# A change to a kernel

A Trainium2 kernel in Tile for eight cores. Each change is traced through the code before it is run; then its result is given, and at the end why.

## The inputs

From the reference program:

~~~python
D_MODEL = 1024
BATCH = 1
SEQ = 2048
DEPTH = 1
MEM_LEN = 256
ATT_WIDTH = D_MODEL // 2
HEAD_DIM = 64
N_ATT_HEADS = ATT_WIDTH // HEAD_DIM
CONV_WIDTH = D_MODEL - ATT_WIDTH
CONV_K = 3
DILATED_PATTERNS = ((128, 1), (512, 4), (2048, 16))
N_MEM_HEADS = 4
MEM_HEAD_DIM = D_MODEL // N_MEM_HEADS
D_FF = 4 * D_MODEL
NORM_EPS = 1e-6
NEG_INF = -1e30
IN_COLS = 3 * ATT_WIDTH + 3 * CONV_WIDTH
kernel_name = "hybrid_dilated_attn_shortconv_block"
_drawn_inputs = setup_float32
def setup_float32(seed: int = 0) -> dict:
    key = jax.random.key(0)
    ks = jax.random.split(key, 17)
    f32 = jnp.float32
    def dense(k, fan_in, shape, gain=1.0):
        return jax.random.normal(k, shape, f32) * (gain * fan_in ** -0.5)
    def gain(k, n):
        return 1.0 + 0.02 * jax.random.normal(k, (n,), f32)
    return {
        "x": jax.random.normal(ks[0], (BATCH, SEQ, D_MODEL), f32),
        "mem": jax.random.normal(ks[1], (BATCH, MEM_LEN, D_MODEL), f32),
        "g_mix": gain(ks[2], D_MODEL),
        "w_in": dense(ks[3], D_MODEL, (D_MODEL, IN_COLS)),
        "conv_w": dense(ks[4], CONV_K, (CONV_K, CONV_WIDTH)),
        "g_attn_out": gain(ks[5], ATT_WIDTH),
        "g_conv_out": gain(ks[6], CONV_WIDTH),
        "w_out": dense(ks[7], D_MODEL, (D_MODEL, D_MODEL), 0.5),
        "g_xattn": gain(ks[8], D_MODEL),
        "g_mem": gain(ks[9], D_MODEL),
        "w_q_mem": dense(ks[10], D_MODEL, (D_MODEL, D_MODEL)),
        "w_kv_mem": dense(ks[11], D_MODEL, (D_MODEL, 2 * D_MODEL)),
        "w_o_mem": dense(ks[12], D_MODEL, (D_MODEL, D_MODEL), 0.5),
        "g_mlp": gain(ks[13], D_MODEL),
        "w_up": dense(ks[14], D_MODEL, (D_MODEL, D_FF)),
        "w_down": dense(ks[15], D_FF, (D_FF, D_MODEL), 0.5),
        "g_final": gain(ks[16], D_MODEL),
    }
def setup_float32(seed=0):
    import zlib
    import numpy as np
    out = dict(_drawn_inputs(seed))
    spreads = {}
    factors = {'g_mix': 3.424,
     'g_attn_out': 8.0,
     'g_conv_out': 8.0,
     'g_xattn': 8.0,
     'g_mem': 8.0,
     'g_mlp': 4.941,
     'g_final': 2.866}
    for name, (base, spread) in spreads.items():
        noise = np.random.default_rng([zlib.crc32(name.encode()), seed]).standard_normal(out[name].shape)
        drawn = base * np.exp(spread * noise) if base else spread * noise
        out[name] = __import__('jax').numpy.asarray(drawn.astype(out[name].dtype))
    for name, factor in factors.items():
        out[name] = (out[name] * factor).astype(out[name].dtype)
    return out
def setup_inputs():
    return {k: jnp.asarray(v).astype(jnp.bfloat16) for k, v in setup_float32(0).items()}
~~~

## The kernel

This version passes the check below. Parts that the changes do not touch are left out, as marked.

~~~python
import concourse.bass as bass
from concourse import mybir
from concourse.libnrt import PhysicalAddress
from concourse.replica_groups import get_dma_mask_from_physical, logical_to_physical_core_id
bf = mybir.dt.bfloat16
f32 = mybir.dt.float32
hf = mybir.dt.float16
PRE = 1.0 / 16
LN16 = 2.772588722239781
LN8 = 2.0794415416798357
A = mybir.ActivationFunctionType
Op = mybir.AluOpType
AX = mybir.AxisListType
CORES = ("core_a", "core_b", "hbm")
GROUPS = [list(range(8))]
EPS = 1e-6
NEG = -1e30
BIG = 3e38
KB = 1024
def to_root(tc, cc, sems, dsts, srcs):
    for arm in tc.SwitchCoreId([mybir.EngineType.Pool], n=256):
        rank = arm.logical % 8
# ... lines 23 to 37 left out
def input_shard_spec():
    return {"x": (None, CORES, None), "w_kv_mem": (None, CORES)}
def kernel(tc, ins, outs):
    nc = tc.nc
    V, S, G = nc.vector, nc.scalar, nc.gpsimd
    with (
        tc.sbuf_pool(name="wp", bufs=1) as wp,
        tc.sbuf_pool(name="el", bufs=1) as el,
        tc.sbuf_pool(name="sb", bufs=1) as sb,
        tc.psum_pool(name="mm", bufs=4) as pm,
        tc.psum_pool(name="oo", bufs=2) as pa,
        tc.psum_pool(name="cv", bufs=2) as pc,
        tc.tile_pool(name="dr", bufs=1, space=bass.MemoryType.DRAM) as dr,
    ):
        def mmt(shape=(128, 512), dt=f32):
            return pm.tile(list(shape), dt, name="mm", tag="mm")
        def att(shape=(128, 512), dt=f32):
            return pa.tile(list(shape), dt, name="oo", tag="oo")
        def cvt(shape=(128, 512), dt=f32):
            return pc.tile(list(shape), dt, name="cv", tag="cv")
        def gate(dma, inst):
            tc.add_manual_dep(dma.ins, inst.ins.name,
                              mybir.DependencyInfo(mybir.DependencyClass.Sync, mybir.DependencyReason.DATA),
                              reason="pace")
        def bc(r, n):
            return r.unsqueeze(1).to_broadcast([r.shape[0], n, r.shape[1]])
        class Ordered:
            on = False
            def matmul(self, *a, **k):
                i = nc.tensor.matmul(*a, **k)
                return tc.keep_in_program_order(i) if self.on else i
            def transpose(self, *a, **k):
                i = nc.tensor.transpose(*a, **k)
                return tc.keep_in_program_order(i) if self.on else i
        T = Ordered()
        class Pinned:
            def __init__(self, engine):
                self.engine = engine
            def __getattr__(self, name):
                return lambda *a, **k: tc.keep_in_program_order(getattr(self.engine, name)(*a, **k))
        D, C = Pinned(V), Pinned(S)
        ko = tc.keep_in_program_order
        S.preload_act_table_set("natural_log_exp_and_others")
        xn = [el.tile([128, 1024], bf, name=f"xn{t}", offset=t * 2 * KB) for t in range(2)]
        gmx = sb.tile([8, 128], bf, name="gmx")
        gst = sb.tile([40, 128], bf, name="gst")
        ga = sb.tile([128, 4], bf, name="ga")
# ... lines 85 to 87 left out
        def load_win(g, deps=(None, None), n=2):
            w = wp.tile([128, 8, 512], bf, name=f"win{g}", offset=g * 8 * KB)
            m = 8 // n
            for h in range(n):
                d = nc.sync.dma_start(out=w[:, h * m:(h + 1) * m, :],
                                      in_=ins["w_in"].rearrange("(k p) n -> p k n", p=128)[:, h * m:(h + 1) * m, g * 512:(g + 1) * 512])
                if deps[h * 2 // n] is not None:
                    gate(d, deps[h * 2 // n])
            return w
# ... lines 97 to 103 left out
        mn = [el.tile([128, 1024], bf, name=f"mn{t}", offset=(4 + t * 2) * KB) for t in range(2)]
        win.append(load_win(2, n=4))
        wkv = wp.tile([128, 8, 256], bf, name="wkv", offset=20 * KB)
        ident = sb.tile([128, 128], bf, name="ident")
        G.memset(ident[:], 0.0)
        G.affine_select(out=ident[:], in_=ident[:], pattern=[[-1, 128]], compare_op=Op.not_equal,
                        fill=1.0, base=0, channel_multiplier=1)
        ones = sb.tile([128, 128], bf, name="ones")
        V.memset(ones[:], 1.0)
        wrm = sb.tile([128, 512], bf, name="wrm")
        V.memset(wrm[:], 0.0)
        epsc = sb.tile([128, 1], f32, name="epsc")
        V.memset(epsc[:], EPS)
        ln16 = sb.tile([128, 3], f32, name="ln16")
# ... lines 118 to 120 left out
        identh = sb.tile([128, 128], hf, name="identh")
# ... lines 122 to 125 left out
        mb = sb.tile([128, 256], f32, name="mb")
        G.memset(mb[:], 0.0)
        G.affine_select(out=mb[:, 0:128], in_=mb[:, 0:128], pattern=[[1, 128]],
                        compare_op=Op.is_ge, fill=NEG, base=0, channel_multiplier=-1)
        G.affine_select(out=mb[:, 128:256], in_=mb[:, 128:256], pattern=[[-1, 128]],
                        compare_op=Op.is_ge, fill=NEG, base=0, channel_multiplier=1)
        mb3 = sb.tile([128, 4, 128], bf, name="mb3")
        G.memset(mb3[:], 0.0)
        G.affine_select(out=mb3[:], in_=mb3[:], pattern=[[0, 4], [-1, 128]],
                        compare_op=Op.is_ge, fill=NEG, base=0, channel_multiplier=1)
        em = sb.tile([128, 2, 256], bf, name="em")
        G.memset(em[:], BIG)
        G.affine_select(out=em[:, :, 0:128], in_=em[:, :, 0:128], pattern=[[0, 2], [1, 128]],
                        compare_op=Op.is_ge, fill=0.0, base=0, channel_multiplier=-1)
        G.affine_select(out=em[:, :, 128:256], in_=em[:, :, 128:256], pattern=[[0, 2], [-1, 128]],
                        compare_op=Op.is_ge, fill=0.0, base=0, channel_multiplier=1)
        um = sb.tile([128, 4], bf, name="um")
        G.memset(um[:], 1.0)
        G.affine_select(out=um[:], in_=um[:], pattern=[[-32, 4]], compare_op=Op.is_ge, fill=0.0,
                        base=0, channel_multiplier=1)
        G.affine_select(out=um[:], in_=um[:], pattern=[[32, 4]], compare_op=Op.is_ge, fill=0.0,
                        base=31, channel_multiplier=-1)
        hs = sb.tile([8, 128], hf, name="hs")
        G.memset(hs[:], 1.0)
        G.affine_select(out=hs[:], in_=hs[:], pattern=[[1, 128]], compare_op=Op.is_ge, fill=0.0,
                        base=0, channel_multiplier=-16)
        G.affine_select(out=hs[:], in_=hs[:], pattern=[[-1, 128]], compare_op=Op.is_ge, fill=0.0,
                        base=15, channel_multiplier=16)
        hsT = sb.tile([128, 8], bf, name="hsT")
        G.memset(hsT[:], 1.0)
        G.affine_select(out=hsT[:], in_=hsT[:], pattern=[[-16, 8]], compare_op=Op.is_ge, fill=0.0,
                        base=0, channel_multiplier=1)
        G.affine_select(out=hsT[:], in_=hsT[:], pattern=[[16, 8]], compare_op=Op.is_ge, fill=0.0,
                        base=15, channel_multiplier=-1)
        hm = sb.tile([128, 8, 2], f32, name="hm")
        V.memset(hm[:], 1.0)
        V.memset(hm[:, 0:1, :], 0.0)
        qa = wp.tile([128, 2048], hf, name="qa", offset=48 * KB)
        ka = wp.tile([128, 2048], hf, name="ka", offset=52 * KB)
        vT = wp.tile([64, 2048], hf, name="vT", offset=56 * KB)
        osr = wp.tile([65, 2048], hf, name="osr", offset=60 * KB)
        va = wp.tile([128, 3, 16, 65], hf, name="va", offset=112 * KB)
        kvall = wp.tile([128, 8, 2, 256], hf, name="kvall", offset=118 * KB + 256)
        R4 = qa[64:68, :].rearrange("p (n u j) -> p n u j", n=4, u=4)
        G.memset(qa[64:128, :], 0.0)
        gT = sb.tile([128, 48], f32, name="gT")
        tg = mmt((128, 1024), bf)
        T.transpose(tg[:, 0:8], gmx[:], ident[0:8, 0:8])
        V.tensor_scalar(gT[:, 0:8], tg[:, 0:8], PRE, None, op0=Op.mult)
        g_mix, g_xat, g_mlp, g_mem, g_cvo = (gT[:, 0:8], gT[:, 8:16], gT[:, 16:24], gT[:, 24:32], gT[:, 32:36])
        cw = gT[:, 36:48].rearrange("p (t c) -> p t c", t=3)
        def gb(g, a, b, n):
            return g[:, a:b].unsqueeze(2).to_broadcast([128, b - a, n])
        def rstd(name, sqt, nch, d, shape=256, pre=False, tag="rst"):
            ps = cvt()
            for k in range(nch):
                T.matmul(ps[:, 0:shape], ones[:], sqt[:, k, :], start=(k == 0), stop=(k == nch - 1))
            r = sb.tile([128, shape], f32, name=name, tag=tag, bufs=2 if tag == "rst" else 1)
            S.activation(r[:], ps[:, 0:shape], A.Ln, bias=epsc[:], scale=1.0 / d)
            if pre == 2:
                rq = sb.tile([128, shape], f32, name=name + "q")
                S.activation(rq[:], r[:], A.Exp, scale=-0.5, bias=ln16[:, 1:2])
                S.activation(r[:], r[:], A.Exp, scale=-0.5, bias=ln16[:, 0:1])
                return r, rq
            if pre:
                S.activation(r[:], r[:], A.Exp, scale=-0.5, bias=ln16[:, 0:1])
            else:
                S.activation(r[:], r[:], A.Exp, scale=-0.5)
            return r
        xg = sb.tile([128, 8, 258], hf, name="xg", tag="t1")
        junk = el.tile([128, 1024], bf, name="junk", offset=16 * KB)
        st = sb.tile([128, 4], f32, name="st")
        rt = sb.tile([128, 4], f32, name="rt")
        dgr = sb.tile([128, 2, 2, 128], hf, name="dgr")
        for t in range(2):
            S.activation(junk[:], xn[t][:], A.Square, accum_out=st[:, t:t + 1])
        S.activation(rt[:, 0:2], st[:, 0:2], A.Ln, bias=epsc[:], scale=1.0 / 1024)
        S.activation(rt[:, 0:2], rt[:, 0:2], A.Exp, scale=-0.5, bias=ln16[:, 0:1])
        xT = sb.tile([128, 8, 256], bf, name="xT", tag="t4")
        tps = [cvt((128, 2, 256), bf), att((128, 2, 256), bf), cvt((128, 2, 256), bf), att((128, 2, 256), bf)]
        for j in range(4):
# ... lines 207 to 212 left out
            else:
                for kk in range(2):
                    k = 2 * j + kk
                    S.activation(xg[:, k, 2:258], tps[j][:, kk, :], A.Copy, scale=g_mix[:, k:k + 1])
        for t in range(2):
            D.tensor_scalar(dgr[:, t, 0, :], identh[:], rt[:, t:t + 1], None, op0=Op.mult)
            D.scalar_tensor_tensor(dgr[:, t, 1, :], identh[:], rt[:, t:t + 1], dgr[:, t, 0, :], op0=Op.mult, op1=Op.subtract)
        for j in range(4):
            D.tensor_copy(xT[:, 2 * j:2 * j + 2, :], tps[j][:])
        bm = sb.tile([128, 32], bf, name="bm")
# ... lines 223 to 225 left out
        for n in (2, 4):
            q = 128 // n
            fb = sb.tile([128, q], f32, name=f"fb{n}")
            V.tensor_reduce(out=fb[:], in_=ident[:].rearrange("p (u v) -> p v u", u=n), axis=AX.X, op=Op.add)
            fold[n] = sb.tile([128, n, q], f32, name=f"fold{n}")
            V.tensor_copy(fold[n][:], bc(fb[:], n))
            fold[n] = fold[n][:].rearrange("p u v -> p (u v)")
        dg = sb.tile([128, 4, 128], hf, name="dg")
        V.memset(dg[64:68], 1.0)
        G.affine_select(out=dg[64:68], in_=dg[64:68], pattern=[[1, 4], [0, 128]], compare_op=Op.is_equal,
                        fill=0.0, base=0, channel_multiplier=-1)
        V.memset(ka[64:128, :], 1.0)
        V.memset(va[:, :, :, 64:65], 1.0)
        nmb = [sb.tile([128, 72], hf, name=f"nmb{i}") for i in range(2)]
        amb = [sb.tile([128, 4, 68], hf, name=f"amb{i}") for i in range(2)]
        for i in range(2):
            G.memset(nmb[i][:, 0:64], 0.0)
            G.memset(amb[i][:, :, 0:64], 0.0)
        n3 = sb.tile([128, 4, 128], hf, name="n3")
        hx = sb.tile([128, 8, 2], hf, name="hx")
        hall = sb.tile([128, 8, 8, 2], hf, name="hall")
        od = wp.tile([128, 4, 256], hf, name="od", offset=126 * KB + 256)
        dn = sb.tile([8, 256], hf, name="dn")
        col1 = tc.collective(replica_groups=GROUPS, shared_outs=[hall[:], qa[0:64, :], ka[0:64, :], vT[:], kvall[:], od[:], dn[:]], sems=6)
        cc = col1.__enter__()
        q1 = qa[:].rearrange("d (n p) -> d n p", n=16)
        k1 = ka[:].rearrange("d (n p) -> d n p", n=16)
        v1 = vT[:].rearrange("d (n p) -> d n p", n=16)
        q2 = qa[:].rearrange("d (n p r) -> d r n p", n=4, r=4)
        k2 = ka[:].rearrange("d (n p r) -> d r n p", n=4, r=4)
        v2 = vT[:].rearrange("d (n p r) -> d r n p", n=4, r=4)
        q3 = qa[:].rearrange("d (p r) -> d r p", r=16)
        k3 = ka[:].rearrange("d (p r) -> d r p", r=16)
        v3 = vT[:].rearrange("d (p r) -> d r p", r=16)
        emf = em[:].rearrange("p a b -> p (a b)")
        mjk = el.tile([128, 256], f32, name="mjk", offset=15 * KB)
        mx3 = sb.tile([128, 16], f32, name="mx3")
        nmx3 = sb.tile([128, 16], hf, name="nmx3")
        def widemax(t):
            ps = att((128, 4, 128))
            T.matmul(ps[:], ident[:], mb3[:], start=True, stop=False)
            for i in range(4):
                r = 4 * t + i
                T.matmul(ps[:, i, :], q3[:, r, :], k3[:, r, :], start=False, stop=(i == 3))
            tc.keep_in_program_order(V.tensor_reduce(out=mx3[:, 4 * t:4 * t + 4], in_=ps[:], axis=AX.X, op=Op.max))
            if t == 3:
                V.tensor_scalar(nmx3[:], mx3[:], -1.0, None, op0=Op.mult)
                for n in range(4):
                    nc.sync.dma_start(out=n3[64:68, n, :], in_=nmx3[32 * n:32 * n + 32, :])
        T.on = True
        dsts, pace = [qa, ka, vT], {}
        memT = sb.tile([128, 8, 256], hf, name="memT", tag="t5")
        mnh = sb.tile([128, 2, 1024], hf, name="mnh", tag="t2")
        def memory():
            for t in range(2):
                C.activation(junk[:], mn[t][:], A.Square, accum_out=st[:, 2 + t:3 + t])
                yield
            C.activation(rt[:, 2:4], st[:, 2:4], A.Ln, bias=epsc[:], scale=1.0 / 1024)
            C.activation(rt[:, 2:4], rt[:, 2:4], A.Exp, scale=-0.5)
            for t in range(2):
                C.activation(mnh[:, t, :], mn[t][:], A.Copy, scale=rt[:, 2 + t:3 + t])
                yield
            for j in range(4):
                tp = att((128, 2, 256), hf)
                for kk in range(2):
                    for t in range(2):
                        k = 2 * j + kk
                        T.transpose(tp[:, kk, t * 128:(t + 1) * 128], mnh[:, t, k * 128:(k + 1) * 128], identh[:])
                for kk in range(2):
                    k = 2 * j + kk
                    C.activation(memT[:, k, :], tp[:, kk, :], A.Copy, scale=g_mem[:, k:k + 1])
                yield
        pid = V.partition_id()
        r2e = sb.tile([128, 258], f32, name="r2e")
        V.tensor_copy(r2e[:, 0:2], hm[:, bass.ds(pid, 1), :].rearrange("p o t -> p (o t)"))
        for g in range(3):
            if g == 2:
                for i in range(2):
                    cc.wait_inc(cc.sems[i], inc, acquire=[dsts[i][:]])
                cc.wait_inc(cc.sems[3], inc, acquire=[hall[:]])
            sr = el.tile([128, 4, 256], hf, name=f"src{g}", offset=(8 + g * 2) * KB)
            ps = [mmt((128, 2, 256)) for _ in range(2)]
            for k in range(8):
                wv = win[g][:, k, :].rearrange("p (m c) -> p c m", c=4)
                for c in range(4):
                    pace[g, k] = T.matmul(ps[c // 2][:, c % 2, :], wv[:, c, :], xg[:, k, 2:258],
                             start=(k == 0 and c % 2 == 0), stop=(k == 7 and c % 2 == 1), skip_group_check=True)
                if g == 0 and k == 6:
                    pr = cvt()
                    for t in range(2):
                        for e in range(2):
                            T.matmul(pr[:, t * 128:(t + 1) * 128], ones[:], dgr[:, t, e, :], start=(e == 0), stop=(e == 1))
                    r1 = sb.tile([128, 256], f32, name="r1")
                    r1q = sb.tile([128, 256], f32, name="r1q")
                    ko(S.activation(r1q[:], pr[:, 0:256], A.Copy, scale=0.125))
                    ko(S.activation(r1[:], pr[:, 0:256], A.Copy))
                if g == 2 and k == 3:
                    V.tensor_tensor(r2e[:, 2:258], r1[:], r1[:], op=Op.mult)
                    tc.keep_in_program_order(V.tensor_copy(
                        xg[:, :, 0:2], hall[:, bass.ds((pid + 7) % 8, 1), :, :].rearrange("p o k t -> p (o k) t")))
            for j in range(2):
                D.tensor_tensor(sr[:, 2 * j:2 * j + 2, :], ps[j][:], bc((r1q if g == 0 else r1)[:], 2), op=Op.mult)
            inc = cc.remote_dma_broadcast_einops(
                dsts[g][0:64, :].rearrange("p (r t) -> p r t", r=8), sr[:],
                remote_sem=cc.sems[g], rearrange="R (S j) c t -> S (c j) R t")
            if g == 0:
                V.tensor_tensor(hx[:], xg[:, :, 256:258], bc(r1[:, 254:256], 8), op=Op.mult)
                cc.remote_dma_broadcast_einops(hall[:], hx[:], remote_sem=cc.sems[3], repeat="R p k t -> S p R k t")
            if g == 1:
# ... lines 335 to 337 left out
                gaf = sb.tile([128, 4], f32, name="gaf")
                V.tensor_copy(gaf[:], ga[:])
                V.tensor_scalar(gT[:, 8:24], gT[:, 8:24], PRE, None, op0=Op.mult)
        cc.wait_inc(cc.sems[2], inc, acquire=[vT[:]])
        w_cg = load_win(4, (pace[1, 2], pace[1, 2]), n=4)
        w_xc = load_win(5, (pace[2, 0], pace[2, 4]), n=4)
        for t in range(2):
            gate(nc.sync.dma_start(out=mn[t][:], in_=ins["mem"][0, t * 128:(t + 1) * 128, :]), pace[2, 7])
        W = {}
        def loads():
            w_bg = load_win(3, (pace["m"], pace["m"]))
            wout = wp.tile([128, 8, 1024], bf, name="wout", offset=64 * KB)
            gate(nc.sync.dma_start(out=wkv[:], in_=ins["w_kv_mem"].rearrange("(k p) n -> p k n", p=128)), pace["m"])
            gate(nc.sync.dma_start(out=wout[:, 4:8, :],
                                   in_=ins["w_out"][512:1024].rearrange("(c p) n -> p c n", p=128)), pace["m"])
            gate(nc.sync.dma_start(out=wout[:, 0:4, :],
                                   in_=ins["w_out"][0:512].rearrange("(m c) n -> m c n", c=4)), pace["m"])
            wqm = wp.tile([128, 8, 1024], bf, name="wqm", offset=80 * KB)
            wom = wp.tile([128, 8, 1024], bf, name="wom", offset=96 * KB)
            for w, nm_ in ((wqm, "w_q_mem"), (wom, "w_o_mem")):
                for h in range(4):
                    gate(nc.sync.dma_start(out=w[:, 2 * h:2 * h + 2, :],
                                           in_=ins[nm_].rearrange("(k p) n -> p k n", p=128)[:, 2 * h:2 * h + 2, :]), pace["m"])
            W.update(bg=w_bg, out=wout, qm=wqm, om=wom)
        o12 = wp.tile([65, 1536], f32, name="o12", offset=0)
        o3s = wp.tile([65, 512], f32, name="o3s", offset=6 * KB)
        def maxpass(n):
            mx = sb.tile([128, 8], f32, name="mx", tag="mx", bufs=2)
            jk = mjk
            for g in range(4):
# ... lines 368 to 384 left out
                if g < 3:
                    yield
            nmx, am = nmb[n % 2], amb[n % 2]
            D.tensor_scalar(nmx[:, 64:72], mx[:], -1.0, None, op0=Op.mult)
            D.tensor_tensor(am[:, :, 64:68], nmx[:, 68:72].unsqueeze(2).to_broadcast([128, 4, 4]),
                            um[:].unsqueeze(1).to_broadcast([128, 4, 4]), op=Op.mult)
            yield
            pt = mmt()
            T.matmul(pt[0:68, 0:128], nmx[:, 0:68], identh[:], start=True, stop=True)
# ... lines 394 to 396 left out
            nm = sb.tile([128, 128], hf, name="nm", tag="nm", bufs=2)
            D.tensor_tensor(nm[64:68, :], n3[64:68, n, :], pt[64:68, 0:128], op=Op.min)
            D.tensor_tensor(nm[64:68, :], nm[64:68, :], pt[64:68, 128:256], op=Op.min)
            D.tensor_tensor(R4[:, n], dg[64:68], bc(nm[64:68, :], 4), op=Op.mult)
            yield
        def exps(ps, width):
            pT = el.tile([128, 512], bf, name="pT", tag="pT", bufs=8, offset=0)
            C.activation(pT[:, 0:width], ps[:, 0:width], A.Exp)
            return pT
        def masks(pT, w, pool):
            if pool:
                G.affine_select(out=pT[:, 0:w].rearrange("p (a b) -> p a b", b=128)[:, 0::2, :],
                                in_=pT[:, 0:w].rearrange("p (a b) -> p a b", b=128)[:, 0::2, :],
                                pattern=[[0, (w // 128 + 1) // 2], [1, 128]], compare_op=Op.is_ge, fill=0.0, base=0,
                                channel_multiplier=-1)
                G.affine_select(out=pT[:, 0:w].rearrange("p (a b) -> p a b", b=128)[:, 1::2, :],
                                in_=pT[:, 0:w].rearrange("p (a b) -> p a b", b=128)[:, 1::2, :],
                                pattern=[[0, w // 256], [-1, 128]], compare_op=Op.is_ge, fill=0.0, base=0,
                                channel_multiplier=1)
            else:
                later.append(lambda: D.tensor_tensor(pT[:, 0:w], pT[:, 0:w], emf[:, 0:w], op=Op.min))
        def triangle(pT, pool):
            v = pT[:].rearrange("p (a b) -> p a b", a=4)
            if pool:
                G.affine_select(out=v, in_=v, pattern=[[0, 4], [1, 128]], compare_op=Op.is_ge, fill=0.0, base=0,
                                channel_multiplier=-1)
            else:
                later.append(lambda: D.tensor_tensor(v, v, em[:, 0:1, 0:128].to_broadcast([128, 4, 128]), op=Op.min))
        pending, later = [], []
        def flush(keep):
            while len(pending) > keep:
                pending.pop(0)()
        def span(n):
            st = {}
            def pv(dst, lhsT, rhs, last=False):
                if not st:
                    st["o"] = att()
                T.matmul(dst(st["o"]), lhsT, rhs, start="first" not in st, stop=last, skip_group_check=True)
                st["first"] = 1
            b0 = 4 * n
            def at(lo, w):
                return lambda o: o[0:65, lo:lo + w]
            def at2(r):
                return lambda o: o[0:65, :].rearrange("d (p r) -> d r p", r=4)[:, r, :]
# ... lines 441 to 445 left out
            def pvA():
                for i in range(2):
                    pv(at(i * 128, 256), va[:, 0, b0 + i, :], pA[:, i * 256:(i + 1) * 256])
            pending.append(pvA)
            yield
            psB = mmt()
            T.matmul(psB[:, 0:256], k1[:, b0 + 2, :], q1[:, b0 + 2:b0 + 4, :], start=True, stop=True)
# ... lines 453 to 459 left out
            def pvB():
                pv(at(256, 256), va[:, 0, b0 + 2, :], pB[:, 0:256])
                pv(at(384, 128), va[:, 0, b0 + 3, :], pB[:, 256:384])
                if n:
                    pv(at(0, 128), va[:, 0, b0 - 1, :], pB[:, 384:512])
            pending.append(pvB)
            yield
            def done():
                if n < 3:
                    C.activation(o12[:, n * 512:(n + 1) * 512], st["o"][0:65, :], A.Copy)
                else:
                    D.tensor_tensor(osr[:, 1536:2048], st["o"][0:65, :], o3s[:], op=Op.add)
            if n == 0:
# ... lines 473 to 477 left out
                def pvC():
                    for r in range(4):
                        pv(at2(r), va[:, 1, r, :], pT[:, r * 128:(r + 1) * 128], last=(r == 3))
                    done()
                pending.append(pvC)
                yield
            else:
                for h in range(2):
# ... lines 486 to 492 left out
                    def pvC(h=h, pT=pT):
                        for i in range(2):
                            r = 2 * h + i
                            pv(at2(r), va[:, 1, 4 * n + r, :], pT[:, i * 256:i * 256 + 128])
                            pv(at2(r), va[:, 1, 4 * n - 4 + r, :], pT[:, i * 256 + 128:i * 256 + 256], last=(r == 3))
                        if h == 1:
                            done()
                    pending.append(pvC)
                    yield
        def wide(t):
            ps = mmt()
            for i in range(4):
                r = 4 * t + i
                T.matmul(ps[:, i * 128:(i + 1) * 128], k3[:, r, :], q3[:, r, :], start=True, stop=True)
            pT = exps(ps, 512)
            triangle(pT, t % 2 == 1)
            def pvW():
                o3 = mmt((128, 4, 128))
                for i in range(4):
                    T.matmul(o3[0:65, i, :], va[:, 2, 4 * t + i, :], pT[:, i * 128:(i + 1) * 128], start=True, stop=True)
                D.tensor_tensor(osr[:].rearrange("d (p r) -> d r p", r=16)[:, 4 * t:4 * t + 4, 0:96], o3[0:65, :, 0:96],
                                o12[:].rearrange("d (p r) -> d r p", r=16)[:, 4 * t:4 * t + 4, 0:96], op=Op.add)
                C.activation(o3s[:].rearrange("d (p r) -> d r p", r=16)[:, 4 * t:4 * t + 4, :], o3[0:65, :, 96:128], A.Copy)
            pending.append(pvW)
        merged = sb.tile([128, 8, 256], hf, name="merged", tag="t3")
        cnv = el.tile([128, 4, 256], f32, name="cnv", offset=16 * KB)
        cgs = wp.tile([128, 4, 258], f32, name="cgs", offset=8 * KB)
        u = wp.tile([128, 4, 258], hf, name="u", offset=13 * KB)
        dgw = wp.tile([128, 4, 3, 128], bf, name="dgw", offset=16 * KB)
        for c in range(4):
            for tap in range(3):
                tc.keep_in_program_order(G.tensor_scalar(dgw[:, c, tap, :], ident[:], cw[:, tap, c:c + 1], None, op0=Op.mult))
        csq = sb.tile([128, 8, 256], bf, name="csq", tag="t2")
        def conv():
            for c in range(4):
                pcg = cvt()
                for k in range(8):
                    T.matmul(pcg[:, 0:258], w_cg[:, k, c * 128:(c + 1) * 128], xg[:, k, :], start=(k == 0), stop=(k == 7))
                    yield
                C.activation(cgs[:, c, :], pcg[:, 0:258], A.Copy)
            for c in range(4):
                pxc = cvt()
                for k in range(8):
                    T.matmul(pxc[:, 0:258], w_xc[:, k, c * 128:(c + 1) * 128], xg[:, k, :], start=(k == 0), stop=(k == 7))
                    yield
                D.tensor_tensor(cgs[:, c, :], pxc[:, 0:258], cgs[:, c, :], op=Op.mult)
                G.tensor_tensor(u[:, c, :], cgs[:, c, :], r2e[:], op=Op.mult)
            for c in range(4):
                pbg = cvt()
                for k in range(8):
                    T.matmul(pbg[:, 0:256], W["bg"][:, k, c * 128:(c + 1) * 128], xg[:, k, 2:258], start=(k == 0), stop=(k == 7))
                    yield
                for tap in range(3):
                    T.matmul(pbg[:, 256:512], dgw[:, c, tap, :], u[:, c, tap:tap + 256], start=(tap == 0), stop=(tap == 2))
                yield
                bgs = sb.tile([128, 256], f32, name="bgs", tag="ct", bufs=1)
                C.activation(bgs[:], pbg[:, 0:256], A.Copy)
                D.tensor_tensor(cnv[:, c, :], pbg[:, 256:512], bgs[:], op=Op.mult)
                (D if c == 3 else G).tensor_tensor(cnv[:, c, :], cnv[:, c, :], r1[:], op=Op.mult)
                C.activation(csq[:, c, :], cnv[:, c, :], A.Square)
            pkv = cvt((128, 2, 256))
            for a in range(2):
                for k in range(8):
                    T.matmul(pkv[:, a, :], wkv[:, k, a * 128:(a + 1) * 128], memT[:, k, :], start=(k == 0), stop=(k == 7))
                    yield
                    if (a, k) == (0, 6):
                        pk.append(rstd("rc", csq, 4, 512))
            pk.append(pkv)
        pk = []
        cgen = conv()
        def fill(x):
            for _ in range(x):
                next(cgen, None)
        def vparts():
            for p, vv in enumerate((v1, v2, v3)):
                tp = att((128, 16, 64), hf)
                for b in range(16):
                    src = vv[:, b, :] if p != 1 else vv[:, b % 4, b // 4, :]
                    T.transpose(tp[:, b, :], src, identh[0:64, 0:64])
                C.activation(va[:, p, :, 0:64], tp[:], A.Copy)
                yield
        vgen = vparts()
        M = [maxpass(n) for n in range(4)]
        mgen = memory()
        for t in range(4):
            fill(4)
            widemax(t)
        for g in range(4):
            next(M[0])
            fill(6)
            if g == 1:
                loads()
            next(mgen)
        next(vgen)
        for g in range(4):
            next(M[1])
            if g == 1:
                next(M[0])
            else:
                next(vgen, None)
            fill(5)
            next(mgen)
        ws = list(range(4))
        for n in range(4):
            sp = span(n)
            for g in range(4):
                next(sp, None)
                flush(2)
                if n < 2:
                    next(M[n + 2])
                for _ in range(2 if (n, g) == (2, 3) else 1 if (n, g) in ((3, 0), (3, 1)) else 0):
                    wide(ws.pop(0))
                while later:
                    later.pop(0)()
                if n < 3 and g == 1:
                    next(M[n + 1])
                fill(3)
        flush(0)
        for _ in cgen:
            pass
        rc, pkv = pk
        def merge_conv(c):
            D.scalar_tensor_tensor(merged[:, 4 + c, :], cnv[:, c, :], g_cvo[:, c:c + 1], rc[:],
                                   op0=Op.mult, op1=Op.mult)
        merge_conv(0)
        merge_conv(1)
        i1 = cc.remote_dma_broadcast_einops(dn[:], osr[64:65, :], remote_sem=cc.sems[5],
                                            rearrange="R o (S t) -> S (R o) t")
        i2 = cc.remote_dma_broadcast_einops(od[:], osr[0:64, :], remote_sem=cc.sems[5],
                                            rearrange="R (c j) (S t) -> S (R j) c t", sizes=dict(c=4))
        kvs = sb.tile([128, 2, 256], hf, name="kvs")
        S.activation(kvs[:], pkv[:], A.Copy)
        merge_conv(2)
        inc = cc.remote_dma_broadcast_einops(kvall[:], kvs[:], remote_sem=cc.sems[4], repeat="R p a m -> S p R a m")
        cc.wait_inc(cc.sems[5], i1 + i2, acquire=[od[:], dn[:]])
        cc.wait_inc(cc.sems[4], inc, acquire=[kvall[:]])
        col1.__exit__(None, None, None)
        pw = [mmt((128, 2, 256)) for _ in range(4)]
        vm = el.tile([128, 2, 4, 2, 128], hf, name="vm", offset=16 * KB)
        def vm_parts():
            for mc in range(2):
                tp = cvt((128, 8, 128), hf)
                for h in range(4):
                    for a in range(2):
                        T.transpose(tp[:, 2 * h + a, :], kvall[:, 4 + h, a, mc * 128:(mc + 1) * 128], identh[:])
                ko(S.activation(vm[:, mc].rearrange("p h a d -> p (h a) d"), tp[:], A.Copy))
        def wout_conv(c, os=range(8)):
            for o in os:
                T.matmul(pw[o // 2][:, o % 2, :], W["out"][:, c, o * 128:(o + 1) * 128], merged[:, c, :],
                         start=(c == 4 and o % 2 == 0), stop=False, skip_group_check=True)
        odq = sb.tile([128, 8, 256], bf, name="odq", tag="t2")
        rdl = sb.tile([8, 256], f32, name="rdl")
        rds = sb.tile([8, 256], f32, name="rds")
        rdh = sb.tile([8, 256], hf, name="rdh")
        S.activation(rdl[:], dn[:], A.Ln)
        S.activation(rdh[:], rdl[:], A.Exp, scale=-1.0)
        S.activation(rds[:], rdl[:], A.Exp, scale=-2.0)
        for j in range(2):
            ko(V.tensor_tensor(odq[:, 2 * j:2 * j + 2, :], od[:, 2 * j:2 * j + 2, :], od[:, 2 * j:2 * j + 2, :], op=Op.mult))
        at_ = el.tile([128, 4, 256], hf, name="at_", offset=10 * KB)
        odg = el.tile([128, 4, 256], hf, name="odg", offset=12 * KB)
        rdb = sb.tile([128, 256], hf, name="rdb")
        merge_conv(3)
# ... lines 656 to 662 left out
        for c in range(2):
            S.activation(odg[:, c, :], od[:, c, :], A.Copy, scale=gaf[:, c:c + 1])
        S.activation(rdb[:], prd[:, 0:256], A.Copy)
        for c in range(2, 4):
            S.activation(odg[:, c, :], od[:, c, :], A.Copy, scale=gaf[:, c:c + 1])
        ssh = sb.tile([8, 256], bf, name="ssh")
        ko(V.tensor_tensor(ssh[:], psh[0:8, 0:256], rds[:], op=Op.mult))
# ... lines 670 to 674 left out
        ra = sb.tile([128, 256], f32, name="ra")
        rah = sb.tile([128, 256], hf, name="rah")
        ko(S.activation(ra[:], pra[:, 0:256], A.Ln, bias=epsc[:], scale=1.0 / 512))
        ko(S.activation(rah[:], ra[:], A.Exp, scale=-0.5))
        wout_conv(7)
        vm_parts()
        for j in range(2):
            ko(V.tensor_tensor(merged[:, 2 * j:2 * j + 2, :], at_[:, 2 * j:2 * j + 2, :], bc(rah[:], 2), op=Op.mult))
        xr = sb.tile([128, 8, 256], f32, name="xr")
        x2g = sb.tile([128, 8, 258], hf, name="x2g", tag="t1")
        sq2 = sb.tile([128, 8, 256], bf, name="sq2", tag="t2")
# ... lines 686 to 689 left out
        for b in range(4):
            for o in (2 * b, 2 * b + 1):
                for c in (2, 3):
                    T.matmul(pw[b][:, o % 2, :], W["out"][:, c, o * 128:(o + 1) * 128], merged[:, c, :],
                             start=False, stop=(c == 3 and o % 2 == 1), skip_group_check=True)
            add = V.tensor_tensor(xr[:, 2 * b:2 * b + 2, :], pw[b][:], xT[:, 2 * b:2 * b + 2, :], op=Op.add)
            fin = add if b == 0 else fin
            for o in (2 * b, 2 * b + 1):
                if o % 2:
                    V.tensor_scalar(x2g[:, o, 0:256], xr[:, o, :], g_xat[:, o:o + 1], None, op0=Op.mult)
                else:
                    S.activation(x2g[:, o, 0:256], xr[:, o, :], A.Copy, scale=g_xat[:, o:o + 1])
            S.activation(sq2[:, 2 * b:2 * b + 2, :], xr[:, 2 * b:2 * b + 2, :], A.Square)
        r2 = rstd("r2", sq2, 8, 1024, pre=1)
        wup = []
        for g in range(8):
            w = wp.tile([128, 8, 512], bf, name=f"wup{g}", offset=g * 8 * KB)
# ... lines 707 to 712 left out
        for g in range(8):
            w = wp.tile([128, 4, 1024], bf, name=f"wdn{g}", offset=(64 + g * 8) * KB)
# ... lines 715 to 719 left out
        for n in (1, 2, 4):
            q, w = 128 // n, 1024 // n
            gf[n] = sb.tile([128, w], bf, name=f"gf{n}")
# ... lines 723 to 725 left out
        T.on = False
        qm = sb.tile([128, 8, 256], hf, name="qm", tag="t5")
        omT = sb.tile([128, 8, 256], hf, name="omT", tag="t3")
        for h in range(4):
# ... lines 730 to 739 left out
            mxm = sb.tile([128, 2], f32, name="mxm", tag="mxm", bufs=2)
            V.tensor_reduce(out=mxm[:], in_=pss[:], axis=AX.X, op=Op.max)
            V.tensor_scalar(mxm[:], mxm[:], -1.0 / 16, None, op0=Op.mult)
            P = el.tile([128, 2, 256], hf, name="P", tag="P", bufs=2, offset=12 * KB)
            sm = sb.tile([128, 2], f32, name="sm", tag="sm", bufs=2)
            for t in range(2):
                S.activation(P[:, t, :], pss[:, t, :], A.Exp, bias=mxm[:, t:t + 1], scale=1.0 / 16, accum_out=sm[:, t:t + 1])
            V.reciprocal(sm[:], sm[:])
            tpm = cvt((128, 2, 256), hf)
            for t in range(2):
                V.tensor_scalar(P[:, t, :], P[:, t, :], sm[:, t:t + 1], None, op0=Op.mult)
                for mc in range(2):
                    T.transpose(tpm[:, mc, t * 128:(t + 1) * 128], P[:, t, mc * 128:(mc + 1) * 128], identh[:])
            pTm = el.tile([128, 2, 256], hf, name="pTm", tag="pTm", bufs=2, offset=14 * KB)
            S.activation(pTm[:], tpm[:], A.Copy)
            po = cvt((128, 2, 256))
            for a in range(2):
                for mc in range(2):
                    T.matmul(po[:, a, :], vm[:, mc, h, a, :], pTm[:, mc, :], start=(mc == 0), stop=(mc == 1))
            S.activation(omT[:, 2 * h:2 * h + 2, :], po[:], A.Copy)
        pw = [mmt((128, 2, 256)) for _ in range(4)]
        for c in range(6):
            for o in range(8):
                T.matmul(pw[o // 2][:, o % 2, :], W["om"][:, c, o * 128:(o + 1) * 128], omT[:, c, :],
                         start=(c == 0 and o % 2 == 0), stop=False, skip_group_check=True)
        x3g = sb.tile([128, 8, 258], hf, name="x3g", tag="t1")
        x3b = sb.tile([128, 8, 256], bf, name="x3b", tag="t4")
        for b in range(4):
            for o in (2 * b, 2 * b + 1):
                for c in (6, 7):
                    T.matmul(pw[b][:, o % 2, :], W["om"][:, c, o * 128:(o + 1) * 128], omT[:, c, :], start=False, stop=(c == 7 and o % 2 == 1), skip_group_check=True)
            V.tensor_tensor(xr[:, 2 * b:2 * b + 2, :], pw[b][:], xr[:, 2 * b:2 * b + 2, :], op=Op.add)
            for o in (2 * b, 2 * b + 1):
                if o % 2:
                    V.tensor_scalar(x3g[:, o, 0:256], xr[:, o, :], g_mlp[:, o:o + 1], None, op0=Op.mult)
                else:
                    S.activation(x3g[:, o, 0:256], xr[:, o, :], A.Copy, scale=g_mlp[:, o:o + 1])
            S.activation(x3b[:, 2 * b:2 * b + 2, :], xr[:, 2 * b:2 * b + 2, :], A.Copy)
        aT = el.tile([128, 32, 256], bf, name="aT", offset=0)
        for i in range(16):
# ... lines 780 to 785 left out
            rl = el.tile([128, 2, 256], f32, name="rl", tag="rl", bufs=2, offset=16 * KB)
# ... lines 787 to 789 left out
        x3nt = sb.tile([128, 2048], bf, name="x3nt", tag="t3")
        obt = sb.tile([128, 2048], bf, name="obt", tag="t5")
        r3q = sb.tile([128, 4], f32, name="r3q")
        base = [0, 1024, 1536, 1792]
        xt1 = sb.tile([128, 1024], bf, name="xt1")
        s3 = sb.tile([128, 2], f32, name="s3")
        rt1 = sb.tile([128, 1], f32, name="rt1")
        for t, (xx, rr) in enumerate(((x3nt[:, 0:1024], r3q[:, 0:1]), (xt1[:], rt1[:]))):
            tp = cvt((128, 1024), bf)
            for k in range(8):
                T.transpose(tp[:, k * 128:(k + 1) * 128], x3b[:, k, t * 128:(t + 1) * 128], ident[:])
            S.activation(xx, tp[:], A.Copy)
            jk = sb.tile([128, 1024], bf, name="jk", tag="t2")
            S.activation(jk[:], xx, A.Square, accum_out=s3[:, t:t + 1])
            S.activation(s3[:, t:t + 1], s3[:, t:t + 1], A.Ln, bias=epsc[:], scale=1.0 / 1024)
            S.activation(rr, s3[:, t:t + 1], A.Exp, scale=-1.0, bias=ln16[:, 2:3])
        for i, (t0, n) in enumerate(subs):
            if n > 1:
# ... lines 808 to 813 left out
        gall = wp.tile([128, 8 * 2048], bf, name="gall", offset=0)
# ... lines 815 to 819 left out
        T.on = True
        def finish(i, x4, s4):
            t0, n = subs[i]
            q, w = 128 // n, 1024 // n
            rf = sb.tile([128, 1], f32, name="rf", tag="rf", bufs=2)
# ... lines 825 to 827 left out
            else:
# ... lines 829 to 831 left out
                tot = tot[:]
            S.activation(rf[:], tot, A.Ln, bias=epsc[:], scale=1.0 / 1024)
            S.activation(rf[:], rf[:], A.Exp, scale=-0.5)
            np = (4, 2, 1, 1)[i]
            ww = w // np
            ps = []
            for p in range(np):
# ... lines 839 to 841 left out
                ps.append((gall[:, c * 8:(c + ww) * 8].rearrange("q (r f) -> q r f", r=8), obt[:, c:c + ww]))
            to_root(tc, cc, [next(sems) for _ in ps], [d for d, _ in ps], [o for _, o in ps])
            for p, (d, _) in enumerate(ps):
                for g in range(n):
                    nc.sync.dma_start(out=orow[t0:t0 + q, :, g * w + p * ww:g * w + (p + 1) * ww], in_=d[g * q:(g + 1) * q])
        x4t = sb.tile([128, 1024], f32, name="x4", tag="t1", bufs=1)
        x4s = [x4t[:], xr[:, 0:2, :].rearrange("p a b -> p (a b)"), xr[:, 2, :], xr[:, 3, :]]
        done = None
        for i, (t0, n) in enumerate(subs):
            q, w = 128 // n, 1024 // n
            x4 = x4s[i]
            s4 = sb.tile([128, 2], f32, name="s4", tag="s4", bufs=2)
            jk = sb.tile([128, 1024], bf, name="jk", tag="t2")
            if n == 1:
                py = [mmt() for _ in range(2)]
                for h in range(2):
# ... lines 858 to 860 left out
                    V.scalar_tensor_tensor(x4[:, c], py[h][:], r3q[:, i:i + 1], x3nt[:, c], op0=Op.mult, op1=Op.add)
                    S.activation(jk[:, c], x4[:, c], A.Square, accum_out=s4[:, h:h + 1])
            else:
                py = mmt((128, w))
                for k in range(32):
                    for g in range(n):
                        T.matmul(py[g * q:(g + 1) * q, :], aT[:, k, t0:t0 + q], wdn[k // 4][:, k % 4, g * w:(g + 1) * w],
                                 start=(k == 0), stop=(k == 31), skip_group_check=True)
                    if done and k == (7 if n == 2 else 14):
                        finish(*done)
                        done = None
                V.scalar_tensor_tensor(x4[:, 0:w], py[:], r3q[:, i:i + 1], x3nt[:, base[i]:base[i] + w], op0=Op.mult, op1=Op.add)
                S.activation(jk[:, 0:w], x4[:, 0:w], A.Square, accum_out=s4[:, 0:1])
            done = (i, x4, s4)
        finish(*done)
        col3.__exit__(None, None, None)
~~~

## The check

Each version is built for the chip and then run in the instruction-level simulator with its race detector on. The run must end, and the outputs must be finite and agree with the reference within bounds. A version can fail by a data race, a semaphore race, a deadlock, NaN or inf, wrong values, a read of memory that it has not written, or a refusal by the build. The simulator fills memory that was never written with NaN and refuses most reads of bytes that still belong to an earlier tile. Tile gives a tile its slot at its first write; tiles of one tag take their slots in the order in which the code first writes them, while other ready work may be reordered; a deadlock over slots is found when the kernel is built.

## Change 1, to the kernel above

~~~diff
--- before.py
+++ after.py
@@ -275,7 +275,7 @@
         T.on = True
         dsts, pace = [qa, ka, vT], {}
         memT = sb.tile([128, 8, 256], hf, name="memT", tag="t5")
-        mnh = sb.tile([128, 2, 1024], hf, name="mnh", tag="t2")
+        mnh = el.tile([128, 2, 1024], hf, name="mnh", offset=8 * KB)
         def memory():
             for t in range(2):
                 C.activation(junk[:], mn[t][:], A.Square, accum_out=st[:, 2 + t:3 + t])
@@ -283,8 +283,8 @@
             C.activation(rt[:, 2:4], st[:, 2:4], A.Ln, bias=epsc[:], scale=1.0 / 1024)
             C.activation(rt[:, 2:4], rt[:, 2:4], A.Exp, scale=-0.5)
             for t in range(2):
-                C.activation(mnh[:, t, :], mn[t][:], A.Copy, scale=rt[:, 2 + t:3 + t])
-                yield
+                D.tensor_scalar(mnh[:, t, :], mn[t][:], rt[:, 2 + t:3 + t], None, op0=Op.mult)
+            yield
             for j in range(4):
                 tp = att((128, 2, 256), hf)
                 for kk in range(2):
@@ -542,6 +542,8 @@
                 for k in range(8):
                     T.matmul(pbg[:, 0:256], W["bg"][:, k, c * 128:(c + 1) * 128], xg[:, k, 2:258], start=(k == 0), stop=(k == 7))
                     yield
+                    if c and k == 5:
+                        C.activation(csq[:, c - 1, :], cnv[:, c - 1, :], A.Square)
                 for tap in range(3):
                     T.matmul(pbg[:, 256:512], dgw[:, c, tap, :], u[:, c, tap:tap + 256], start=(tap == 0), stop=(tap == 2))
                 yield
@@ -549,12 +551,13 @@
                 C.activation(bgs[:], pbg[:, 0:256], A.Copy)
                 D.tensor_tensor(cnv[:, c, :], pbg[:, 256:512], bgs[:], op=Op.mult)
                 (D if c == 3 else G).tensor_tensor(cnv[:, c, :], cnv[:, c, :], r1[:], op=Op.mult)
-                C.activation(csq[:, c, :], cnv[:, c, :], A.Square)
             pkv = cvt((128, 2, 256))
             for a in range(2):
                 for k in range(8):
                     T.matmul(pkv[:, a, :], wkv[:, k, a * 128:(a + 1) * 128], memT[:, k, :], start=(k == 0), stop=(k == 7))
                     yield
+                    if (a, k) == (0, 3):
+                        C.activation(csq[:, 3, :], cnv[:, 3, :], A.Square)
                     if (a, k) == (0, 6):
                         pk.append(rstd("rc", csq, 4, 512))
             pk.append(pkv)
@@ -582,7 +585,8 @@
             fill(6)
             if g == 1:
                 loads()
-            next(mgen)
+            if g > 1:
+                next(mgen)
         next(vgen)
         for g in range(4):
             next(M[1])
@@ -590,8 +594,9 @@
                 next(M[0])
             else:
                 next(vgen, None)
-            fill(5)
-            next(mgen)
+            fill(6)
+            if g == 0:
+                next(mgen)
         ws = list(range(4))
         for n in range(4):
             sp = span(n)
@@ -606,6 +611,8 @@
                     later.pop(0)()
                 if n < 3 and g == 1:
                     next(M[n + 1])
+                if n == 0:
+                    next(mgen)
                 fill(3)
         flush(0)
         for _ in cgen:
~~~

### Trace

1. The diff, in order.
 - `mnh` moves from pool `sb`, tag `t2`, to pool `el` at offset 8 KB, still [128, 2, 1024] fp16 (4096 bytes per partition).
 - In `memory`, the two scalings of `mn` into `mnh` go from the pinned scalar engine to the pinned vector engine, with one yield after both instead of one each.
 - In `conv`, the square of `cnv[:, c-1]` into `csq[:, c-1]` is placed after yield k == 5 of the next `c`; the old one at the end of `c` goes.
 - In the `pkv` loop, the square for index 3 comes after yield (0, 3).
 - The first driver loop calls `next(mgen)` only for g = 2, 3.
 - The second loop uses `fill(6)` and calls `next(mgen)` only at g = 0.
 - Span n = 0 calls `next(mgen)` on each g.

2. Generator count. `mgen` is called with a bare `next`, so one call too many raises StopIteration, and one too few leaves `memT` partly unwritten. Yields are now 2 squares + 1 scaling + 4 transposes = 7. Calls are 2 + 1 + 4 = 7. Call 1 squares t = 0, call 2 squares t = 1, call 3 does Ln, Exp and both scalings, and calls 4 to 7 do j = 0..3. Call 7 traces both copies into `memT[:, 6]` and `memT[:, 7]` before its yield. The counts agree, as 8 and 8 did before.

3. Bytes of `mnh`: `el` 8192 to 12288. Which printed `el` tiles touch that range?
 - `src0` takes 8192 to 10240 and `src1` takes 10240 to 12288.
 - `src2` and `odg` start at 12288, `mjk` at 15360, `junk` and `cnv` at 16384.
 - `mn` takes 4096 to 8192, and the eight `pT` slots 0 to 8192. Neither reaches 8192.
 - `at_` (10240 to 12288) and `aT` (0 to 16384) come later.

 So only `src0` and `src1` are predecessors, and both are last read by the remote broadcasts for g = 0 and g = 1. Lines 97 to 103 are left out and are not guessed at.

4. Can `mnh` be written while a broadcast still reads `src0` or `src1`? Before the change those bytes were reused only by `at_` and `aT`, after `col1.__exit__`. Now the reuse lies inside the open collective. `cc.wait_inc(cc.sems[i], inc, acquire=[dsts[i][:]])` proves arrival of data in this core; it does not prove that this core's own sends are done, so it cannot close the question. What orders the write is the tile release: `sr[:]` is the operand of an instruction traced through Tile, and a tile is released only after all its accessors. `mnh`, overlapping two tiles, has to wait for both releases. The waiting instruction is the vector scaling, traced after the g = 2 projection and all the first max passes. Whether the release waits for a remote send's local completion rests on Tile's accounting of that operand. No printed line shows it being bypassed, so the point stays a small residual risk.

5. Could that wait form a cycle? The sends of g = 0 and 1 go into `qa` and `ka`, whose arrival is awaited by every core before its g = 2 work. They do not need this core's later vector work. No cycle follows.

6. Data and legality of the new vector operation. `D.tensor_scalar(mnh[:, t, :], mn[t][:], rt[:, 2 + t:3 + t], None, op0=Op.mult)` reads bf16 from SBUF, an fp32 [128, 1] scalar from SBUF, and writes fp16 to SBUF. All start at partition 0, so the quadrant rule for two SBUF inputs does not arise. `rt[:, 2:4]` is written by the Ln and Exp of the same call, just before, and `st` columns 2 and 3 by calls 1 and 2. The Trainium skill warns that instruction order alone does not make results visible; this crossing is between scalar and vector engines and is a tracked tile dependency. Values are normalised rows, well inside fp16.

7. Release of `mn` against `pT`. `pT` slots 4 to 7 lie over `mn`. All exps are traced from the spans on, and the last read of `mn` is call 3, in the second loop at g = 0. The release therefore precedes every `pT` write in trace order.

8. Release of `mnh`. Its last reads are the transposes of call 7, in span 0 at g = 3. `at_` and `aT` are written after the collective, so no later owner is traced before them.

9. Slots of tag `oo` (2 bufs), now that the memory transposes fall in span 0. Earlier users, among them four `widemax` tiles and three `vparts` tiles, each end in a reduce or copy traced before. In span 0:
 - g = 0: pending holds 1; j0 is written and copied out.
 - g = 1: pending holds 2; j1 likewise.
 - g = 2: pending is 3, `flush(2)` runs `pvA`, whose `att()` takes one slot; then j2 takes the other.
 - g = 3: the span is exhausted; j3 needs j2's slot, freed by j2's copies on the scalar engine.

 The accumulator of span 0 is held until `pvC` runs `done()` in span 1, g = 1, where no memory tile remains. Span 1's accumulator is first written at its g = 2. Never more than two are live, and each release is traced before the write that needs it. No slot deadlock follows.

10. Does j2 inside the open accumulation of span 0 disturb it? The Trainium skill states that starting flags clear the bits of a bank's zero region. `oo` tiles are padded to a bank, so j2 and j3 are in the other bank.

11. Conv fill count. 16 from `widemax`, 24 in the first loop, 24 in the second (20 before): 64. Conv yields are 32 + 32 + 36 + 16 = 116.
 - `loads()` runs after 28 nexts; `W["bg"]` is first used by next 65, in span 0. Present.
 - Next 33 starts `w_xc`, loaded by then.
 - The first `cnv` write follows yield 73, in next 74: span 1, g = 0, after 64 + 12 = 76 nexts would end span 0. Corrected: span 0 brings the count from 64 to 76, so next 74 is in span 0, g = 3.

12. `cnv` lies over `junk`. The last `junk` writes are the squares of calls 1 and 2, in the first loop, long before next 74. The release comes in order.

13. `memT` before `pkv`. The `pkv` matmuls start at next 101. Call 7 comes before the fill of span 0, g = 3, at count 73. All eight `memT` slices are traced as written.

14. The squares. c = 1, k = 5 writes `csq[:, 0]`; c = 2 writes 1; c = 3 writes 2; (0, 3) of `pkv` writes 3. Each reads a `cnv` slice finished by the previous body: Pool for 0 to 2, vector for 3. `rstd("rc", csq, 4, 512)` comes at (0, 6), after all four. The sources of each square are traced earlier, so pinned scalar order holds no cycle; `bgs` with one buffer depends only on the preceding vector product.

15. Tag `cv` (2 bufs) at `rstd`: `pkv` holds one slot, and the last `pbg` was freed by `bgs` and the `cnv` product, traced at next 101. Free for `ps`.

16. Tag `t2` now starts with `csq` rather than `mnh`; both are 4096 bytes, so the slot size keeps and no printed tile waits on anything new.

17. Weighing. No count, slot, operand or order printed fails. The riskiest new access is the vector write of `mnh` over `src0` and `src1` while the collective is open. It is closed by the release of `sr` after its accessors, among them `cc.remote_dma_broadcast_einops(dsts[g][0:64, :]..., sr[:], ...)`. If that accounting omitted the local send, a data race would be the first failure. The forecast is a pass.

Verdict before the run: it passes the check (chance of passing: 84 in 100).

### Result

The version passed the check.

## Why change 1 passed

A near version read memory that it had not written, or went out of bounds:

~~~text
concourse.bass_interp.WorkerFailure: Worker process crashed during simulation: 1 (exit code 1), 2 (exit code 1), 3 (exit code 1), 4 (exit code 1), 5 (exit code 1), 6 (exit code 1), 7 (exit code 1), 8 (exit code 1)
Worker 1 raised RuntimeError: Attempt to read data for sbuf tensor memT_291 (id: 61) accessed memory that's uninitialized
(The other workers' errors are in this exception's `raised`, and on stderr.)
~~~

From that version to this one:

~~~diff
--- before.py
+++ after.py
@@ -276,5 +276,5 @@
         dsts, pace = [qa, ka, vT], {}
         memT = sb.tile([128, 8, 256], hf, name="memT", tag="t5")
-        mnh = sb.tile([128, 2, 1024], hf, name="mnh", tag="t2")
+        mnh = el.tile([128, 2, 1024], hf, name="mnh", offset=8 * KB)
         def memory():
             for t in range(2):
@@ -283,5 +283,4 @@
             C.activation(rt[:, 2:4], st[:, 2:4], A.Ln, bias=epsc[:], scale=1.0 / 1024)
             C.activation(rt[:, 2:4], rt[:, 2:4], A.Exp, scale=-0.5)
-            yield
             for t in range(2):
                 D.tensor_scalar(mnh[:, t, :], mn[t][:], rt[:, 2 + t:3 + t], None, op0=Op.mult)
~~~

The code decides it: `memory()` is resumed only by bare `next(mgen)`, so whatever follows the last yield reached is never traced. The easiest break is the number of yields against the number of calls. This version yields twice for the squares, once after both scalings and four times for `j`: 7. The calls are two under `if g > 1:`, one under `if g == 0:` and four under `if n == 0:`, also 7, so the seventh call traces `C.activation(memT[:, k, :], tp[:, kk, :], A.Copy, ...)` for k = 6 and 7.

The near version differs only in the place of `mnh` and one more `yield`, after the Exp. It has 8 yields for the same 7 calls: the last call stops after `j = 2`, and `memT[:, 6]` and `memT[:, 7]` are never written. The `pkv` matmuls read `memT[:, k, :]` for k up to 7, and the message names `memT_291` as uninitialized. One call too many would instead have raised StopIteration while building (not run).

The other new risk is `mnh` at 8192 to 12288 over `src0` and `src1`, which the `sr` broadcasts of g = 0 and g = 1 read. The wait on arrivals does not cover this core's own reads; the tracked release of `sr` does. The run with the race detector reported nothing there.

On a chip. No chip run of this version is shown, and a pass in the simulator leaves that open.

The trace in hindsight. The forecast was right. Step 2 decided it: 7 yields against 7 calls, which is exactly what the near version misses by one. Step 5 is false in "whose arrival is awaited by every core before its g = 2 work": `cc.wait_inc` holds later accesses of `qa`, `ka` and `hall`, and the g = 2 matmuls read `win[2]` and `xg[:, k, 2:258]`, so they do not wait. The absence of a cycle still stands. Step 11 wrote "span 1, g = 0" and corrected it itself: next 74 falls in span 0, g = 3. Step 4 left open whether the tile release covers the core's own send; the clean run settles that for the simulator only. Step 3 set aside left-out lines.

To carry over. When a yield is moved in a generator driven by bare `next` calls, recount its yields against all the calls, and check that the last call traces the last write that a later reader needs.
